# A change to a kernel

A Trainium2 kernel in Tile for eight cores. Each change is traced through the code before it is run; then its result is given, and at the end why.

## The inputs

From the reference program:

~~~python
D_MODEL = 1024
BATCH = 1
SEQ = 256
DEPTH = 2
CTX_LEN = 256
GRID_W = 64
N_MOD = 9
D_FF = 2816
EPS = 1e-6
A_HEADS = 4
A_HEAD_DIM = 128
A_WIDTH = A_HEADS * A_HEAD_DIM
MLSTM_CHUNK = 128
CONV_W = 3
B_GROUPS = 4
B_GROUP_DIM = 128
B_WIDTH = B_GROUPS * B_GROUP_DIM
SGU_CHUNK = 128
EVEN_IN = 4 * A_WIDTH + 4 * A_HEADS + 2 * B_WIDTH
EVEN_MIX = A_WIDTH + B_WIDTH
C_HEADS = 16
C_KV_HEADS = 4
C_GROUP = C_HEADS // C_KV_HEADS
C_HEAD_DIM = 64
WINDOW = 128
ATTN_BLOCK = 128
ODD_QKV = (C_HEADS + 2 * C_KV_HEADS) * C_HEAD_DIM
ROPE_BASE = 10000.0
N_EVEN = (DEPTH + 1) // 2
N_ODD = DEPTH // 2
kernel_name = 'hybrid_mlstm_sgu_swa_dit_block'
f32 = jnp.float32
_drawn_inputs = setup_float32
def setup_float32(seed: int = 0) -> dict:
    key = jax.random.key(0)
    ks = jax.random.split(key, 20)
    D = D_MODEL
    def nrm(k, shape, scale):
        return jax.random.normal(k, shape, jnp.float32) * scale
    is_forget = jnp.array([0.0, 1.0, 0.0, 1.0], jnp.float32)[:, None]
    forget_lin = jnp.linspace(3.0, 6.0, A_HEADS, dtype=jnp.float32)[None, :]
    return {
        'x': nrm(ks[0], (BATCH, SEQ, D), 1.0),
        'c': nrm(ks[1], (BATCH, D), 1.0),
        'ctx': nrm(ks[2], (BATCH, CTX_LEN, D), 1.0),
        'c_ctx': nrm(ks[3], (D,), 1.0),
        'ada_w': nrm(ks[4], (DEPTH, D, N_MOD * D), 0.5 * D ** -0.5),
        'ada_b': nrm(ks[5], (DEPTH, N_MOD * D), 0.02),
        'ffn_w_in': nrm(ks[6], (DEPTH, 2, D, 2 * D_FF), D ** -0.5),
        'ffn_w_out': nrm(ks[7], (DEPTH, 2, D_FF, D), D_FF ** -0.5),
        'even_w_in': nrm(ks[8], (N_EVEN, D, EVEN_IN), D ** -0.5),
        'even_w_out': nrm(ks[9], (N_EVEN, EVEN_MIX, D), EVEN_MIX ** -0.5),
        'mlstm_conv': nrm(ks[10], (N_EVEN, CONV_W, 2 * A_WIDTH), CONV_W ** -0.5),
        'mlstm_gate_b': is_forget * forget_lin + nrm(ks[11], (N_EVEN, 4, A_HEADS), 0.1),
        'mlstm_norm': 1.0 + nrm(ks[12], (N_EVEN, A_HEADS, A_HEAD_DIM), 0.05),
        'sgu_norm': 1.0 + nrm(ks[13], (N_EVEN, B_WIDTH), 0.05),
        'sgu_ws': nrm(ks[14], (N_EVEN, B_GROUPS, SGU_CHUNK, SGU_CHUNK), SGU_CHUNK ** -0.5),
        'sgu_b': 1.0 + nrm(ks[15], (N_EVEN, B_GROUPS, SGU_CHUNK), 0.1),
        'odd_w_qkv': nrm(ks[16], (N_ODD, D, ODD_QKV), D ** -0.5),
        'odd_w_out': nrm(ks[17], (N_ODD, C_HEADS * C_HEAD_DIM, D), (C_HEADS * C_HEAD_DIM) ** -0.5),
        'attn_sink': nrm(ks[18], (N_ODD, C_HEADS), 0.5),
        'final_norm': 1.0 + nrm(ks[19], (D,), 0.05),
    }
def setup_float32(seed=0):
    import zlib
    import numpy as np
    out = dict(_drawn_inputs(seed))
    spreads = {}
    factors = {'mlstm_norm': 8.0, 'sgu_norm': 7.518, 'sgu_b': 3.764, 'attn_sink': 40.877}
    for name, (base, spread) in spreads.items():
        noise = np.random.default_rng([zlib.crc32(name.encode()), seed]).standard_normal(out[name].shape)
        drawn = base * np.exp(spread * noise) if base else spread * noise
        out[name] = __import__('jax').numpy.asarray(drawn.astype(out[name].dtype))
    for name, factor in factors.items():
        out[name] = (out[name] * factor).astype(out[name].dtype)
    return out
def setup_inputs():
    return {k: jnp.asarray(v).astype(jnp.bfloat16) for k, v in setup_float32(0).items()}
~~~

## The kernel

This version passes the check below. Parts that the changes do not touch are left out, as marked.

~~~python
import numpy as np
import ml_dtypes
import concourse.bass as bass
from concourse import mybir
from contextlib import ExitStack
STOP = 6
BF = mybir.dt.bfloat16
F32 = mybir.dt.float32
AF = mybir.ActivationFunctionType
ALU = mybir.AluOpType
AX = mybir.AxisListType
NEGBIG = -1e30
EPS = 1e-6
GROUP = [list(range(8))]
MW = (128, 128, 96)
ALL8 = ("core_a", "core_b", "hbm")
SYNC = 0.16
def input_shard_spec():
    return {
        "ada_w": (None, ALL8, None),
        "c": (None, ALL8),
        "c_ctx": (ALL8,),
        "ffn_w_out": (None, None, ALL8, None),
        "odd_w_out": (None, ALL8, None),
    }
def _consts():
    P = 128
    p = np.arange(P)
    R, a = p // 16, p % 16
    ident = np.eye(P)
    sel16 = (a[:, None] == np.arange(16)[None]).astype(float)
    hh, aa = np.repeat(np.arange(4), 16), np.tile(np.arange(16), 4)
# ... lines 33 to 40 left out
    def eps_rows(n):
        v = np.float32(EPS * n)
        hi = np.float32(ml_dtypes.bfloat16(v))
        out = np.zeros((P, P), np.float32)
        out[0] = hi
        out[1] = v - hi
        return out
    early = np.concatenate([ident, sel16, eps_rows(1024)[:, 0:32]], 1)
    late = np.concatenate([sel_h, eps_rows(128), band0, band1, rotT], 1)
    t = np.arange(256)
# ... lines 51 to 71 left out
    f = lambda x: np.ascontiguousarray(x).astype(np.float32)
    return b(early), b(late), f(f32s), b(np.stack(core_b)), f(np.stack(core_f))
class Event:
    def __init__(self):
        self.t = None
class Bank:
    def __init__(self, tile):
        self.tile = tile
        self.free = 0.0
class Order:
    def __init__(self, banks):
        self.free = {}
        self.threads = []
        self.banks = [Bank(b) for b in banks]
        self.cur = None
        self.seq = 0
    def spawn(self, gen, at=None, prio=None):
        ev = Event()
        t = at if at is not None else (self.cur["t"] if self.cur else 0.0)
        pr = prio if prio is not None else (self.cur["prio"] if self.cur else 0)
        self.seq += 1
        th = dict(gen=gen, t=t, prio=pr, req=None, ev=ev, seq=self.seq)
        self._advance(th, None)
        return ev
    def _advance(self, th, val):
        prev, self.cur = self.cur, th
        try:
            th["req"] = th["gen"].send(val)
            if th not in self.threads:
                self.threads.append(th)
        except StopIteration:
            th["ev"].t = th["t"]
            if th in self.threads:
                self.threads.remove(th)
        self.cur = prev
    def rel(self, bank):
        bank.free = self.cur["t"]
        self.banks.append(bank)
    def run(self):
        while self.threads:
            best = None
            for th in self.threads:
                r = th["req"]
                if isinstance(r, Event):
                    if r.t is None:
                        continue
# ... lines 118 to 124 left out
                else:
                    st = th["t"] + r
                k = (st, th["prio"], th["seq"])
                if best is None or k < best[0]:
                    best = (k, th)
# ... lines 130 to 134 left out
            r = th["req"]
            if isinstance(r, Event):
                th["t"] = st
                self._advance(th, None)
# ... lines 139 to 150 left out
def dve(n):
    return ("dve", 0.07 + n * 1.04e-3)
def act(n):
    return ("act", 0.055 + n * 0.83e-3)
def pe(count, n, f=1):
    return ("pe", count * f * max(n / 2400.0, 0.027))
def kernel(tc, ins, outs):
    nc = tc.nc
    V, S, T, G, SP = nc.vector, nc.scalar, nc.tensor, nc.gpsimd, nc.sync
    c_early, c_late, c_f32, c_cb, c_cf = _consts()
    d_early = nc.inline_tensor(c_early, name="c_early")
    d_late = nc.inline_tensor(c_late, name="c_late")
    d_f32 = nc.inline_tensor(c_f32, name="c_f32")
    d_cb = nc.inline_tensor(c_cb, name="c_cb")
    d_cf = nc.inline_tensor(c_cf, name="c_cf")
    with ExitStack() as es:
        cp = es.enter_context(tc.sbuf_pool(name="cp", bufs=1))
        wp = es.enter_context(tc.sbuf_pool(name="wp", bufs=1))
        rp = es.enter_context(tc.sbuf_pool(name="rp", bufs=1))
        pp = es.enter_context(tc.psum_pool(name="pp", bufs=1))
        od = Order([pp.tile([128, 512], F32, name=f"bank{i}") for i in range(8)])
        spawn, rel = od.spawn, od.rel
        recv, names = {}, []
        def rbuf(key, shape, dt, share=None):
            recv[key] = recv[share] if share else rp.tile(shape, dt, name="rv_" + key)
            names.append(key)
        rbuf("m0A", [128, 8, 48], F32)
        rbuf("m0B", [128, 8, 96], F32)
        rbuf("m1A", None, None, "m0A")
        rbuf("m1B", None, None, "m0B")
        order = ["0f0", "0mx", "0f1", "1f0", "1mx", "1f1"]
        for s in (0, 1):
            for i, st in enumerate(order):
                if st == "1f1" and s == 0:
                    continue
                rbuf(f"ag{st}{s}", [128, 8, 256], BF, f"ag{order[i - 2]}{s}" if i >= 2 else None)
            rsl = ["0f0", "0f1", "1f0"] + (["1mx", "1f1"] if s else [])
            for i, st in enumerate(rsl):
                rbuf(f"rs{st}{s}", [128, 2, 1024], BF, f"rs{rsl[i - 1]}{s}" if i >= 1 else None)
            rbuf(f"ss{s}", [128, 8, 2], F32)
            rbuf(f"eh{s}", [128, 2, 128], BF)
            rbuf(f"eo{s}", [128, 8, 64], BF)
        rbuf("fin", [128, 2, 1024], BF, "rs0f00" if STOP == 6 else None)
        cc = es.enter_context(tc.collective(
            replica_groups=GROUP, shared_outs=[t_[:] for t_ in {id(v): v for v in recv.values()}.values()],
            sems=len(names)))
        sem = dict(zip(names, cc.sems))
        es.enter_context(tc.manual_schedule())
        pid = SP.partition_id()
        hd = pid // 2
        rl = pid % 2
        def xchg(key, src, dur=1.46, **kw):
            dst = recv[key][:]
            yield ("pool", 0.1)
            inc = cc.remote_dma_broadcast_einops(dst, src, remote_sem=sem[key], **kw)
            cc.wait_inc(sem[key], inc, acquire=[dst])
            yield 0.3
            yield ("dma", dur)
            yield 0.4
        AG = dict(repeat="R p f -> S p R f")
        def ct(name, shape, dt=F32):
            return cp.tile(shape, dt, name=name)
        early = ct("early", [128, 176], BF)
        ident, sel16, epsD = early[:, 0:128], early[:, 128:144], early[:, 144:176]
        cT = ct("cT", [128, 2], BF)
        rows = ct("rows", [16, 128], BF)
        brow = [ct(f"brow{l}", [72, 128], BF) for l in range(2)]
        late = ct("late", [128, 64 + 4 * 128], BF)
        selh, epsH, rotT = late[:, 0:64], late[:, 64:192], late[:, 448:576]
        band = [late[:, 192:320], late[:, 320:448]]
        cb = ct("cb", [128, 1024], BF)
        tri = cb[:, 0:512].rearrange("p (c t) -> p c t", c=2)
        neg = cb[:, 512:1024].rearrange("p (c t) -> p c t", c=2)
        cf = ct("cf", [128, 35])
        gsel = cf[:, 0:32].rearrange("p (g j) -> p g j", g=2)
        fl0, fl1 = cf[:, 32:33], cf[:, 33:34]
        bc = ct("bc", [128, 16 + 128 + 2], BF)
        wg16 = ct("wg16", [128, 8, 16], BF)
        wsr = ct("wsr", [128, 128], BF)
        cs = ct("cs", [128, 512])
        wqk = wp.tile([128, 8, 256], BF, name="wqk")
        wtm = wp.tile([128, 8, 256], BF, name="wtm")
        wog = wp.tile([128, 8, 128], BF, name="wog")
        woE = wp.tile([128, 8, 1024], BF, name="woE")
        woO = wp.tile([128, 1024], BF, name="woO")
        wv = wp.tile([128, 8, 64], BF, name="wv")
        wi_t = [wp.tile([128, 8, 2, 352], BF, name=f"wi{i}") for i in range(2)]
        wo_t = [wp.tile([128, 3, 1024], BF, name=f"wo{i}") for i in range(2)]
        ada_t = [wp.tile([128, 3072], BF, name=f"ada{i}") for i in range(3)]
        xo = [ct(f"xo{s}", [32, 1024], BF) for s in range(2)]
        ready = {}
        inflight = []
        def ev(name):
            return ready.setdefault(name, Event())
        def arrive(name, dur):
            yield ("dma", dur)
            yield 1.9
            if name:
                ev(name).t = od.cur["t"]
        def load(name, dst, src, mb, q=None, after=None):
            q = q or SP
            if after:
                yield ev(after)
            if q is SP and len(inflight) >= 3:
                yield inflight[-3][1]
            yield ("sp" if q is SP else "act", 0.42)
            ins_ = q.dma_start(out=dst, in_=src)
            if q is SP:
                if len(inflight) >= 3:
                    tc.add_manual_dep(ins_.ins, inflight[-3][0].ins.name, mybir.DependencyInfo(
                        mybir.DependencyClass.Sync, mybir.DependencyReason.DATA), reason="pace the loads")
                e = spawn(arrive(name, mb / 0.34), prio=9)
                inflight.append((ins_, e))
            else:
                spawn(arrive(name, mb / 0.34), prio=9)
        def kp_(ap):
            return ap.rearrange("(k p) f -> p k f", p=128)
        def load_w(l, j, after=None):
            i = (2 * l + j) % 2
            src = ins["ffn_w_in"][l, j]
            for g in range(2):
                yield from load(f"wi{l}{j}{g}", wi_t[i][:, :, g, :],
                                kp_(src[:, bass.ds(pid * 352 + g * 2816, 352)]), 0.72, after=after)
            so = ins["ffn_w_out"][l, j]
            yield from load(None, wo_t[i][:, 0:2, :], so[0:256, :].rearrange("(m p) d -> p m d", p=128), 0.52, after=after)
            yield from load(f"wo{l}{j}", wo_t[i][0:96, 2, :], so[256:352, :], 0.2)
        def load_ada(l, c, after=None):
            yield from load(f"ada{l}{c}", ada_t[c][:], ins["ada_w"][l][:, c * 3072:(c + 1) * 3072], 0.79, after=after)
        ew, ow = ins["even_w_in"][0], ins["odd_w_qkv"][0]
        def loads_sp():
            yield from load_ada(0, 0)
            for s, nm in ((0, "ctx"), (1, "x")):
                for t in range(2):
                    yield from load(f"xo{s}{t}", xo[s][t * 16:(t + 1) * 16, :],
                                    ins[nm][0, bass.ds(pid * 16 + t * 128, 16), :], 0.05)
            yield from load_w(0, 0)
            yield from load_ada(0, 1)
            yield from load_ada(0, 2)
            yield from load(None, wqk[:, :, 0:128], kp_(ew[:, bass.ds(hd * 128, 128)]), 0.4)
            yield from load("wqk", wqk[:, :, 128:256], kp_(ew[:, bass.ds(hd * 128 + 512, 128)]), 0.4)
            yield from load("wg16", wg16[:], kp_(ew[:, 2048:2064]), 0.2)
            yield from load("cf", cf[:], d_cf[bass.ds(pid, 1), :, :].rearrange("o p f -> p (o f)"), 0.05)
            yield from load("cb", cb[:], d_cb[bass.ds(pid, 1), :, :].rearrange("o p f -> p (o f)"), 0.26)
            yield from load(None, wtm[:, :, 0:128], kp_(ew[:, bass.ds(hd * 128 + 1024, 128)]), 0.4)
            yield from load("wtm", wtm[:, :, 128:256], kp_(ew[:, bass.ds(hd * 128 + rl * 512 + 2064, 128)]), 0.4)
            yield from load("wog", wog[:], kp_(ew[:, bass.ds(hd * 128 + 1536, 128)]), 0.4)
            for w in range(3):
                yield from load(None, rows[w * 2:w * 2 + 2, :],
                                ins["mlstm_conv"][0, w].rearrange("(j h p) -> j h p", j=2, h=4)[:, bass.ds(hd, 1), :].rearrange("j h p -> (j h) p"), 0.02)
            yield from load(None, rows[14:15, :], ins["sgu_norm"][0:1, bass.ds(hd * 128, 128)], 0.02)
            yield from load(None, rows[15:16, :], ins["mlstm_norm"][0, bass.ds(hd, 1), :], 0.02)
            yield from load(None, bc[:, 16:144], ins["sgu_b"][0, bass.ds(hd, 1), :].rearrange("a b -> (a b)").partition_broadcast(128), 0.05)
            yield from load("small", wsr[:], ins["sgu_ws"][0, bass.ds(hd, 1), :, :].rearrange("o p q -> p (o q)"), 0.05)
            for q in range(4):
                yield from load(f"woE{q}", woE[:, 2 * q:2 * q + 2, :],
                                ins["even_w_out"][0][q * 256:(q + 1) * 256, :].rearrange("(k p) d -> p k d", p=128), 0.52)
            yield from load_w(0, 1)
            for c in range(3):
                yield from load_ada(1, c, after=f"adafree{c}")
            yield from load("sink", bc[:, 144:146], ins["attn_sink"][0, bass.ds(pid * 2, 2)].partition_broadcast(128), 0.05)
            yield from load("cs", cs[:], d_f32[:, :], 0.26)
            yield from load_w(1, 0, after="wfree00")
            yield from load(None, wqk[:, :, 0:128], kp_(ow[:, bass.ds(pid * 128, 128)]), 0.4, after="wqkfree")
            yield from load("wqO", wqk[:, :, 128:192], kp_(ow[:, bass.ds(hd * 64 + 1024, 64)]), 0.4)
            yield from load("wv", wv[:], kp_(ow[:, bass.ds(hd * 64 + 1280, 64)]), 0.4)
            yield from load("woO", woO[:], ins["odd_w_out"][0], 0.26)
            yield from load_w(1, 1, after="wfree01")
        def loads_act():
            yield from load(None, cT[:, 0:1], ins["c_ctx"].rearrange("(p o) -> p o", o=1), 0.1, S)
            yield from load("cT", cT[:, 1:2], ins["c"][0].rearrange("(p o) -> p o", o=1), 0.1, S)
            yield from load("early", early[:], d_early[:, :], 0.05, S)
            yield from load("brow0", brow[0][:], ins["ada_b"][0].rearrange("(b p) -> b p", p=128), 0.03, S)
            yield from load("late", late[:], d_late[:, :], 0.15, S)
            yield from load("brow1", brow[1][:], ins["ada_b"][1].rearrange("(b p) -> b p", p=128), 0.03, S)
            yield from load("gb", bc[:, 0:16], ins["mlstm_gate_b"][0].rearrange("a b -> (a b)").partition_broadcast(128), 0.02, S)
            yield from load("fn", rows[6:14, :], ins["final_norm"].rearrange("(k p) -> k p", p=128), 0.02, S)
        onesD = ct("onesD", [128, 1], BF)
        G.memset(onesD[:], 1.0 / 1024)
        onesH = ct("onesH", [128, 1], BF)
        G.memset(onesH[:], 1.0 / 128)
        mhalf = ct("mhalf", [128, 2])
        G.memset(mhalf[:], -0.5)
        onesF = ct("onesF", [128, 128])
        G.memset(onesF[:], 1.0)
        identF = ct("identF", [128, 128])
        mod = [ct(f"mod{l}", [128, 9, 8, 2]) for l in range(2)]
        biasT = [ct(f"biasT{l}", [128, 9, 8]) for l in range(2)]
        sT = ct("sT", [128, 2], BF)
        E = {}
        h = [ct(f"h{s}", [128, 8, 32]) for s in range(2)]
        class Tiles:
            pass
        st_ = []
        for s in range(2):
            q = Tiles()
            q.sq = ct(f"sq{s}", [128, 256], BF)
            q.g1 = ct(f"g1{s}", [128, 8, 32])
            q.g2 = ct(f"g2{s}", [128, 8, 32])
            q.n = ct(f"n{s}", [128, 8, 32], BF)
            q.tmp = q.g2
            q.r32 = ct(f"r32{s}", [32, 1])
            q.act = ct(f"act{s}", [128, 3, 256], BF)
            q.th = [ct(f"th{s}{i}", [128, 256]) for i in range(2)]
            q.gg = [ct(f"gg{s}{i}", [128, 256]) for i in range(2)]
            q.ys = ct(f"ys{s}", [128, 2, 1024], BF)
            q.nat = ct(f"nat{s}", [128, 16, 128], BF)
            q.qr = ct(f"qr{s}", [128, 2, 258], BF)
            q.f512 = ct(f"f512{s}", [128, 512])
            q.qk = ct(f"qk{s}", [128, 2, 256], BF)
            q.vx = ct(f"vx{s}", [128, 2, 129], BF)
            q.W = ct(f"W{s}", [128, 2 + 2 * s, 256], BF)
            q.Sw = ct(f"Sw{s}", [128, 2 + 2 * s, 256], BF)
            q.ge = q.gg[0][:].rearrange("p (t c) -> p t c", t=2)
            q.sgx = q.th[1][:].rearrange("p (t c) -> p t c", t=2)
            q.mt = q.g1[:].rearrange("p d t -> p (d t)")
            q.tho = q.th[0]
            q.vg = ct(f"vg{s}", [128, 2, 128], BF)
            q.po = ct(f"po{s}", [128, 8, 2, 32], BF)
            q.hp = ct(f"hp{s}", [128, 2, 128], BF)
            q.sqh = ct(f"sqh{s}", [128, 128], BF)
            q.t1 = q.gg[1]
            q.rh = ct(f"rh{s}", [128, 1])
            q.mix = ct(f"mix{s}", [128, 8, 32], BF)
            q.sm = ct(f"sm{s}", [128, 40])
            st_.append(q)
            V.memset(q.qr[:, :, 0:1], 0.0)
            V.memset(q.qr[:, :, 257:258], 0.0)
            V.memset(q.vx[:, :, 128:129], 1.0)
        def init_h(s):
            yield ev("early")
            yield ev(f"xo{s}0")
            yield ev(f"xo{s}1")
            b = yield "bank"
            pt = b.tile
            yield pe(8, 32)
            for d in range(8):
                T.matmul(pt[:, d * 32:(d + 1) * 32], xo[s][:, d * 128:(d + 1) * 128], ident[0:32, 0:32],
                         start=True, stop=True)
            yield dve(256)
            V.tensor_copy(h[s][:], pt[:, 0:256].rearrange("p (d t) -> p d t", d=8))
            rel(b)
        def cond():
            yield ev("cT")
            tz, tz2 = ct("tz", [128, 2]), ct("tz2", [128, 2])
            yield act(2)
            S.activation(tz[:], cT[:], AF.Tanh, scale=0.5)
            yield dve(2)
            V.scalar_tensor_tensor(tz2[:], tz[:], 1.0, cT[:], ALU.add, ALU.mult)
            yield dve(2)
            V.tensor_scalar(sT[:], tz2[:], 0.5, None, ALU.mult)
            ev("sT").t = od.cur["t"]
        def bias_prep(l):
            yield ev(f"brow{l}")
            yield ev("early")
            b = yield "bank"
            pb = b.tile
            yield pe(1, 72)
            T.matmul(pb[:, 0:72], brow[l][:], ident[0:72, 0:72], start=True, stop=True)
            yield dve(72)
            V.tensor_copy(biasT[l][:].rearrange("p m d -> p (m d)"), pb[:, 0:72])
            rel(b)
            for m in (1, 4, 7):
                yield dve(8)
                V.tensor_scalar(biasT[l][:, m, :], biasT[l][:, m, :], 1.0, None, ALU.add)
            ev(f"bias{l}").t = od.cur["t"]
        def mod_part(l, part):
            key = f"m{l}{part}"
            chunks = (0,) if part == "A" else (1, 2)
            yield ev("sT")
            b = yield "bank"
            pm = b.tile
            ncol = 48 * len(chunks)
            for i, c in enumerate(chunks):
                yield ev(f"ada{l}{c}")
                yield pe(24, 2)
                for j in range(24):
                    o = 48 * i + 2 * j
                    T.matmul(pm[:, o:o + 2], ada_t[c][:, j * 128:(j + 1) * 128], sT[:], start=True, stop=True)
                ev(f"adafree{c}").t = od.cur["t"]
            ms = ct("ms_" + key, [128, ncol])
            yield dve(ncol)
# ... lines 432 to 434 left out
            m0, m1 = (0, 3) if part == "A" else (3, 9)
            dst = mod[l][:, m0:m1].rearrange("p m d s -> p (m d) s")
            red = ct("red_" + key, [128, ncol // 2, 2])
            yield dve(ncol * 8)
            V.tensor_reduce(red[:].rearrange("p b s -> p (b s)"), recv[key][:].rearrange("p r c -> p c r"), AX.X, ALU.add)
            yield ev(f"bias{l}")
            yield dve(ncol)
            V.tensor_tensor(dst, red[:], biasT[l][:, m0:m1].rearrange("p m d -> p (m d)").unsqueeze(2).broadcast_to(
                [128, 8 * (m1 - m0), 2]), ALU.add)
            for m in (2, 8):
                if m0 <= m < m1:
                    yield dve(16)
                    V.tensor_scalar(mod[l][:, m], mod[l][:, m], 0.25, None, ALU.mult)
            ev(key).t = od.cur["t"]
        def mcol(l, m, s):
            return mod[l][:, m, :, s].unsqueeze(2).broadcast_to([128, 8, 32])
        def ssq(s):
            q = st_[s]
# ... lines 453 to 455 left out
            yield pe(9, 1)
            T.matmul(b.tile[0:32, 0:1], epsD, onesD[:], start=True, stop=False)
            for d in range(8):
                T.matmul(b.tile[0:32, 0:1], q.sq[:, d * 32:(d + 1) * 32], onesD[:], start=False, stop=(d == 7))
# ... lines 460 to 462 left out
            G.tensor_tensor(q.r32[:], q.r32[:], mhalf[0:32, 0:1], ALU.pow)
            return b
        def norm_send(s, l, msh, msc, key):
            q = st_[s]
            yield ev(f"m{l}A" if msh == 0 else f"m{l}B")
            def scale():
                yield dve(256)
                V.tensor_tensor(q.g1[:], h[s][:], mcol(l, msc, s), ALU.mult)
            e = spawn(scale())
            b = yield from ssq(s)
            yield pe(1, 32, 4)
            T.matmul(b.tile[:, 64:96], q.r32[:].broadcast_to([32, 128]), identF[0:32, 0:32], start=True, stop=True)
            yield e
            yield dve(256)
# ... lines 477 to 481 left out
        def mov(key, k):
            return recv[key][:].rearrange("p r (k t a) -> p k t r a", k=8, t=2)[:, k]
        def movr(key, k):
            return recv[key][:, :, k * 32:(k + 1) * 32]
        def tra(ap):
            return ap.rearrange("p (t r a) -> p t r a", t=2, r=8)
        def natural(s, key):
            src = recv[key][:].rearrange("p r (c a) -> p c r a", c=16)
            for i in range(4):
                yield ("dve", 0.205)
                V.tensor_copy(st_[s].nat[:, 4 * i:4 * i + 4, :].rearrange("p c (r a) -> p c r a", r=8),
                              src[:, 4 * i:4 * i + 4])
        def reduce_back(s, key, m, l):
            rv = recv[key]
            b = yield "bank"
            pr = b.tile
            yield pe(16, 16)
            for t in range(2):
                for d in range(8):
                    o = d * 32 + t * 16
                    T.matmul(pr[:, o:o + 16], rv[:, t, d * 128:(d + 1) * 128], sel16, start=True, stop=True)
            yield from resid(s, l, m, b)
        def resid(s, l, m, b):
            q = st_[s]
            yield ev(f"m{l}A" if m == 2 else f"m{l}B")
            yield dve(256)
            V.tensor_tensor(q.tmp[:], b.tile[:, 0:256].rearrange("p (d t) -> p d t", d=8), mcol(l, m, s), ALU.mult)
            rel(b)
            yield dve(256)
            V.tensor_tensor(h[s][:], h[s][:], q.tmp[:], ALU.add)
        def evict(b, dst, i):
            if i % 2 == 0:
                yield act(512)
                S.copy(dst, b.tile[:])
            else:
                yield dve(512)
                V.tensor_copy(dst, b.tile[:])
            rel(b)
        def ffn(s, l, j):
            q = st_[s]
            key = f"ag{l}f{j}{s}"
            wi, wo = wi_t[(2 * l + j) % 2], wo_t[(2 * l + j) % 2]
            evs = []
            def post(m, b):
                mw = MW[m]
                pg = b.tile
                th, gg = q.th[m % 2], q.gg[m % 2]
                yield act(256)
                S.activation(th[0:mw, :], pg[0:mw, 0:256], AF.Tanh, scale=0.5)
                yield dve(256)
                V.scalar_tensor_tensor(gg[0:mw, :], th[0:mw, :], 1.0, pg[0:mw, 0:256], ALU.add, ALU.mult)
                yield dve(256)
                V.tensor_tensor(q.act[0:mw, m, :], gg[0:mw, :], pg[0:mw, 256:512], ALU.mult)
                rel(b)
            for m in range(3):
                mw = MW[m]
                b = yield "bank"
                for g in range(2):
                    yield ev(f"wi{l}{j}{g}")
                    yield pe(8, 256)
                    for k in range(8):
                        T.matmul(tra(b.tile[0:mw, g * 256:(g + 1) * 256]), wi[:, k, g, m * 128:m * 128 + mw],
                                 mov(key, k), start=(k == 0), stop=(k == 7))
                evs.append(spawn(post(m, b)))
            yield ev(f"wo{l}{j}")
            bs, evo = [], []
            def mm2(b, t, dh, ms):
                for m in ms:
                    mw = MW[m]
                    T.matmul(b.tile[:], q.act[0:mw, m, t * 128:(t + 1) * 128], wo[0:mw, m, dh * 512:(dh + 1) * 512],
                             start=(m == 0), stop=(m == 2))
# ... lines 553 to 560 left out
            for i in range(4):
                yield pe(1, 512)
                mm2(bs[i], i // 2, i % 2, (2,))
                evo.append(spawn(evict(bs[i], q.ys[:, i // 2, (i % 2) * 512:(i % 2 + 1) * 512], i)))
            if s == 1 or l == 1:
                ev(f"wfree{l}{j}").t = od.cur["t"]
            for e in evo:
                yield e
            yield from xchg(f"rs{l}f{j}{s}", q.ys[:], rearrange="R (S a) t d -> S (R a) t d", sizes={"a": 16})
            yield from reduce_back(s, f"rs{l}f{j}{s}", 2 if j == 0 else 8, l)
        def even_prep():
            for n_ in ("early", "fn", "small", "cf", "wg16", "gb", "cb"):
                yield ev(n_)
            b = yield "bank"
            pb = b.tile
            yield pe(2, 64)
            T.matmul(pb[:, 0:16], rows[:], ident[0:16, 0:16], start=True, stop=True)
            T.matmul(pb[:, 128:256], wsr[:], ident, start=True, stop=True)
            cols = ct("cols", [128, 16])
            yield dve(16)
# ... lines 581 to 606 left out
            for i in range(6):
                yield dve(64)
                V.tensor_scalar(dg[:, i, :], ident, cols[:, i:i + 1], None, ALU.mult)
            E["dg"] = dg
            nt = ct("ntri", [128, 2, 256])
# ... lines 612 to 623 left out
            yield dve(2)
            V.tensor_scalar(gr[:, 2:4], cf[:, 32:34], 0.5, None, ALU.mult)
            E["gr"], E["mh"], E["hf0"], E["hf1"] = gr[:, 0:1], gr[:, 1:2], gr[:, 2:3], gr[:, 3:4]
            sb = ct("sbB", [128, 128])
            yield dve(128)
            V.tensor_scalar(sb[:], bc[:, 16:144], fl1, None, ALU.mult)
            E["sb"] = sb
            ev("prep").t = od.cur["t"]
        def fn_prep():
            yield ev("fn")
            yield ev("prep")
            b = yield "bank"
            yield pe(1, 8)
            T.matmul(b.tile[:, 0:16], rows[:], ident[0:16, 0:16], start=True, stop=True)
            fnc = ct("fnc", [128, 8])
            yield dve(8)
            V.tensor_copy(fnc[:], b.tile[:, 6:14])
            rel(b)
            E["fn"] = fnc
            ev("fnc").t = od.cur["t"]
        def bcl(col):
            return col.broadcast_to([128, 128])
        def even(s):
            q, q0 = st_[s], st_[0]
# ... lines 648 to 655 left out
            def conv(bq):
# ... lines 657 to 669 left out
                rel(b)
                ev(f"qk{s}").t = od.cur["t"]
            def gates(bg):
                yield dve(4)
# ... lines 674 to 699 left out
                for t in range(2):
                    T.matmul(pb[:, 128 + t * 128:256 + t * 128], bcl(a_[:, t:t + 1]), identF[:], start=True, stop=True)
                row = pb[:, 128:384]
                init = NEGBIG
# ... lines 704 to 713 left out
                def side():
# ... lines 715 to 720 left out
                    if s == 0:
# ... lines 722 to 728 left out
                        V.tensor_scalar(acx, a_, gt, None, ALU.add)
                        ev("ctxg").t = od.cur["t"]
                    rel(b)
                es_ = spawn(side())
                b2 = yield "bank"
                for c in range(2):
                    yield ("pe", 0.55)
                    o = c * 256
                    T.matmul(b2.tile[:, o:o + 256], ident, E["ngT"][:, c, :], start=True, stop=False)
                    for t in range(2):
                        T.matmul(b2.tile[:, o + t * 128:o + (t + 1) * 128], bcl(nM[:, t:t + 1]), identF[:],
# ... lines 740 to 743 left out
                if s == 1:
                    b3 = yield "bank"
                    yield pe(2, 128, 4)
                    for t in range(2):
                        T.matmul(b3.tile[:, t * 128:(t + 1) * 128], bcl(nM[:, t:t + 1]), identF[:], start=True, stop=True)
                    for c in range(2):
                        yield act(256)
# ... lines 751 to 753 left out
            def vmix(bm):
                pm = bm.tile[:].rearrange("p (t f) -> p t f", t=2)
                yield act(256)
                S.copy(q.vx[:, :, 0:128], pm[:, :, 0:128])
                ev(f"vx{s}").t = od.cur["t"]
                g = pm[:, :, 128:256]
                yield act(256)
# ... lines 761 to 787 left out
                for t in range(2):
                    T.matmul(b.tile[:, t * 128:(t + 1) * 128], q.vg[:, t, :], E["ws"][:], start=True, stop=True)
                for t in range(2):
                    yield dve(128)
# ... lines 792 to 798 left out
            def og(bo):
                yield act(256)
                S.activation(q.tho[:], bo.tile[:, 0:256], AF.Tanh, scale=0.5)
                rel(bo)
                yield dve(256)
                V.tensor_scalar(q.po[:, :, 1, :], q.tho[:].rearrange("p (r t) -> p r t", r=8), 1.0, E["mh"],
                                ALU.add, ALU.mult)
            e_nat = spawn(natural(s, key))
            yield ev("prep")
            yield ev("wqk")
            bq = yield "bank"
            for j in range(2):
                yield pe(8, 256)
                for k in range(8):
                    T.matmul(tra(bq.tile[:, j * 256:(j + 1) * 256]), wqk[:, k, j * 128:(j + 1) * 128], mov(key, k),
                             start=(k == 0), stop=(k == 7))
            e_conv = spawn(conv(bq))
# ... lines 816 to 822 left out
            e_g = spawn(gates(bg))
            yield ev("wtm")
            bm = yield "bank"
            for t in range(2):
                yield pe(8, 256)
                for k in range(8):
                    T.matmul(bm.tile[:, t * 256:(t + 1) * 256], q.nat[:, 2 * k + t, :], wtm[:, k, :],
                             start=(k == 0), stop=(k == 7))
            e_v = spawn(vmix(bm))
            yield ev("wog")
            bo = yield "bank"
            yield pe(8, 256)
            for k in range(8):
                T.matmul(bo.tile[:, 0:256].rearrange("p (r t) -> p r t", r=8), wog[:, k, :], movr(key, k),
                         start=(k == 0), stop=(k == 7))
            if s == 1:
                ev("wqkfree").t = od.cur["t"]
            done["o"] = spawn(og(bo))
            yield e_conv
            yield e_g
            if s == 1:
                yield ev("qk0")
                yield ev("vx0")
            c0 = 0.25 * 128 ** -0.5
            for ks in range(s + 1):
                b = yield "bank"
                yield pe(2, 256)
                for c in range(2):
                    T.matmul(b.tile[:, c * 256:(c + 1) * 256], st_[ks].qk[:, 1, c * 128:(c + 1) * 128], q.qk[:, 0, :],
                             start=True, stop=True)
                yield dve(512)
                V.scalar_tensor_tensor(q.Sw[:, 2 * ks:2 * ks + 2, :].rearrange("p c t -> p (c t)"), b.tile[:], c0,
                                       q.W[:, 2 * ks:2 * ks + 2, :].rearrange("p c t -> p (c t)"), ALU.mult, ALU.mult)
                rel(b)
# ... lines 857 to 870 left out
            def ev1():
                yield act(128)
                S.mul(q.hp[:, 1, :], pn[:, 1, 0:128], dn[:, 1:2])
# ... lines 874 to 883 left out
            for t in range(2):
                T.matmul(ph[:, t * 64:(t + 1) * 64], recv[f"eh{s}"][:, t, :], selh, start=True, stop=True)
            def gate_out():
                yield e_v
                ro = recv[f"eo{s}"][:].rearrange("p (h r) (c t a) -> p h r c t a", r=2, c=2, t=2)
                uo = recv[f"eo{s}"][:].rearrange("p (h r) (c t) -> p h r c t", r=2, c=2)
                yield dve(128)
                V.tensor_tensor(q.mix[:, 4:8, :], uo[:, :, 0, 0, :], uo[:, :, 1, 0, :], ALU.mult)
                for t in range(2):
                    yield dve(64)
                    V.tensor_tensor(q.t1[:, t * 64:(t + 1) * 64].rearrange("p (h a) -> p h a", h=4),
                                    ph[:, t * 64:(t + 1) * 64].rearrange("p (h a) -> p h a", h=4),
                                    ro[:, :, 0, 1, t, :], ALU.mult)
# ... lines 897 to 899 left out
            yield pe(2, 1)
            T.matmul(ph[:, 256:257], epsH, onesH[:], start=True, stop=False)
            T.matmul(ph[:, 256:257], q.sqh[:], onesH[:], start=False, stop=True)
            yield dve(1)
            V.tensor_copy(q.rh[:], ph[:, 256:257])
            yield ("pool", 0.25)
            G.tensor_tensor(q.rh[:], q.rh[:], mhalf[:, 0:1], ALU.pow)
            yield pe(1, 128, 4)
            T.matmul(ph[:, 384:512], bcl(q.rh[:, 0:1]), identF[:], start=True, stop=True)
            yield e_go
            yield dve(128)
# ... lines 911 to 923 left out
        O = {}
        wq = wqk
        def odd_prep():
            yield ev("sink")
            sk = ct("sk", [128, 4])
            yield dve(2)
            V.tensor_copy(sk[:, 0:2], bc[:, 144:146])
            yield dve(2)
            V.tensor_scalar(sk[:, 2:4], bc[:, 144:146], -1.0, None, ALU.mult)
            O["sk"] = sk
            yield ev("wqO")
            yield dve(256)
            V.tensor_copy(wq[:, :, 192:256], wq[:, :, 128:192])
            ev("wqO2").t = od.cur["t"]
        kTc = ct("kTc", [128, 256], BF)
        v1 = [ct(f"v1_{s}", [128, 2, 64], BF) for s in range(2)]
        def odd_v(s, key):
            yield from natural(s, key)
            yield ev("wv")
            b = yield "bank"
            yield pe(16, 64)
# ... lines 945 to 952 left out
        def odd_kv_ctx():
            key = "ag1mx0"
            spawn(odd_v(0, key))
            yield ev("wqO2")
            b = yield "bank"
            yield pe(8, 256)
            for k in range(8):
                T.matmul(tra(b.tile[:, 0:256]), wq[:, k, 128:256], mov(key, k), start=(k == 0), stop=(k == 7))
            yield act(256)
            S.copy(kTc[:], b.tile[:, 0:256])
            rel(b)
            ev("kTc").t = od.cur["t"]
        def odd_attn():
# ... lines 966 to 1002 left out
            def unit(t, j):
# ... lines 1004 to 1019 left out
                P_ = ct(f"P_{u}", [128, 512], BF)
# ... lines 1021 to 1036 left out
                PT = ct(f"PT{u}", [128, 512], BF)
# ... lines 1038 to 1074 left out
            def tr():
                yield ev("fnc")
                yield dve(256)
                V.tensor_tensor(fb[:], h[1][:], E["fn"][:].unsqueeze(2).broadcast_to([128, 8, 32]), ALU.mult)
                for hf in range(2):
                    b = yield "bank"
                    bs.append(b)
                    yield pe(4, 128)
                    for d in range(4):
                        T.matmul(b.tile[0:32, d * 128:(d + 1) * 128], fb[:, hf * 4 + d, :], ident, start=True, stop=True)
# ... lines 1085 to 1120 left out
        def ident_f():
            yield ev("early")
            yield dve(64)
            V.tensor_copy(identF[:], ident)
        spawn(loads_sp(), prio=5)
        spawn(loads_act(), prio=5)
        spawn(ident_f())
        spawn(cond(), prio=2)
        spawn(bias_prep(0), prio=3)
        spawn(mod_part(0, "A"), prio=2)
        spawn(stream(0), prio=0)
        spawn(stream(1), prio=1)
        spawn(mod_part(0, "B"), prio=2)
        spawn(even_prep(), prio=4)
        spawn(fn_prep(), prio=4)
        spawn(bias_prep(1), prio=4)
        spawn(mod_part(1, "A"), prio=4)
        spawn(mod_part(1, "B"), prio=4)
        spawn(odd_prep(), prio=4)
        od.run()
~~~

## The check

Each version is built for the chip and then run in the instruction-level simulator with its race detector on. The run must end, and the outputs must be finite and agree with the reference within bounds. A version can fail by a data race, a semaphore race, a deadlock, NaN or inf, wrong values, a read of memory that it has not written, or a refusal by the build. The simulator fills memory that was never written with NaN and refuses most reads of bytes that still belong to an earlier tile. Tile gives a tile its slot at its first write; tiles of one tag take their slots in the order in which the code first writes them, while other ready work may be reordered; a deadlock over slots is found when the kernel is built. The race detector takes semaphore waits and drains, with what follows from them, as order. Queue order serves between TensorE's matmuls and transposes, except in the row-tile case below; on another engine it does not order a compute instruction's write after an earlier compute instruction's read, whatever the distance. It also counts as data races, when nothing orders them, two engines on one PSUM bank and 32-partition quadrant, reads included; two matmuls from different row tiles of one tiling mode into one bank and quadrant; and two Pool instructions in which different Q7 cores both read or both write the same 16 partitions, the cores being counted from each operand's start partition. A wait on an engine's compute instruction covers its earlier compute instructions. Most reads of SBUF or PSUM bytes last written under another tensor's name are refused, padding included.

## Change 1, to the kernel above

~~~diff
--- before.py
+++ after.py
@@ -196,17 +196,20 @@
             sems=len(names)))
         sem = dict(zip(names, cc.sems))
         es.enter_context(tc.manual_schedule())
-        pid = SP.partition_id()
-        hd = pid // 2
-        rl = pid % 2
         def xchg(key, src, dur=1.46, **kw):
             dst = recv[key][:]
             yield ("pool", 0.1)
             inc = cc.remote_dma_broadcast_einops(dst, src, remote_sem=sem[key], **kw)
             cc.wait_inc(sem[key], inc, acquire=[dst])
+            sent[key] = G.nop()
+            ev("sent_" + key).t = od.cur["t"]
             yield 0.3
             yield ("dma", dur)
             yield 0.4
+        sent = {}
+        ready = {}
+        def ev(name):
+            return ready.setdefault(name, Event())
         AG = dict(repeat="R p f -> S p R f")
         def ct(name, shape, dt=F32):
             return cp.tile(shape, dt, name=name)
@@ -237,63 +240,72 @@
         wi_t = [wp.tile([128, 8, 2, 352], BF, name=f"wi{i}") for i in range(2)]
         wo_t = [wp.tile([128, 3, 1024], BF, name=f"wo{i}") for i in range(2)]
         ada_t = [wp.tile([128, 3072], BF, name=f"ada{i}") for i in range(3)]
-        xo = [ct(f"xo{s}", [32, 1024], BF) for s in range(2)]
-        ready = {}
+        ys_t = [ct(f"ys{s}", [128, 2, 1024], BF) for s in range(2)]
         inflight = []
-        def ev(name):
-            return ready.setdefault(name, Event())
         def arrive(name, dur):
             yield ("dma", dur)
             yield 1.9
             if name:
                 ev(name).t = od.cur["t"]
-        def load(name, dst, src, mb, q=None, after=None):
+        def after_of(ins_, dep):
+            tc.add_manual_dep(ins_.ins, dep.ins.name, mybir.DependencyInfo(
+                mybir.DependencyClass.Sync, mybir.DependencyReason.DATA), reason="pace the loads")
+        def load(name, dst, src, mb, q=None, after=None, hold=None):
             q = q or SP
             if after:
                 yield ev(after)
+            if hold:
+                yield ev("sent_" + hold)
             if q is SP and len(inflight) >= 3:
                 yield inflight[-3][1]
             yield ("sp" if q is SP else "act", 0.42)
             ins_ = q.dma_start(out=dst, in_=src)
+            if hold:
+                after_of(ins_, sent[hold])
             if q is SP:
                 if len(inflight) >= 3:
-                    tc.add_manual_dep(ins_.ins, inflight[-3][0].ins.name, mybir.DependencyInfo(
-                        mybir.DependencyClass.Sync, mybir.DependencyReason.DATA), reason="pace the loads")
+                    after_of(ins_, inflight[-3][0])
                 e = spawn(arrive(name, mb / 0.34), prio=9)
                 inflight.append((ins_, e))
             else:
                 spawn(arrive(name, mb / 0.34), prio=9)
         def kp_(ap):
             return ap.rearrange("(k p) f -> p k f", p=128)
-        def load_w(l, j, after=None):
+        def load_wi(l, j, g, after=None, hold=None):
+            yield from load(f"wi{l}{j}{g}", wi_t[(2 * l + j) % 2][:, :, g, :],
+                            kp_(ins["ffn_w_in"][l, j][:, bass.ds(pid * 352 + g * 2816, 352)]), 0.72, after=after, hold=hold)
+        def load_wo(l, j, after=None, hold=None):
             i = (2 * l + j) % 2
-            src = ins["ffn_w_in"][l, j]
-            for g in range(2):
-                yield from load(f"wi{l}{j}{g}", wi_t[i][:, :, g, :],
-                                kp_(src[:, bass.ds(pid * 352 + g * 2816, 352)]), 0.72, after=after)
             so = ins["ffn_w_out"][l, j]
-            yield from load(None, wo_t[i][:, 0:2, :], so[0:256, :].rearrange("(m p) d -> p m d", p=128), 0.52, after=after)
+            yield from load(None, wo_t[i][:, 0:2, :], so[0:256, :].rearrange("(m p) d -> p m d", p=128), 0.52, after=after, hold=hold)
             yield from load(f"wo{l}{j}", wo_t[i][0:96, 2, :], so[256:352, :], 0.2)
-        def load_ada(l, c, after=None):
-            yield from load(f"ada{l}{c}", ada_t[c][:], ins["ada_w"][l][:, c * 3072:(c + 1) * 3072], 0.79, after=after)
+        def load_ada(l, c, after=None, hold=None):
+            yield from load(f"ada{l}{c}", ada_t[c][:], ins["ada_w"][l][:, c * 3072:(c + 1) * 3072], 0.79, after=after, hold=hold)
+        def even_w(w, c0, off, name, hold=None):
+            yield from load(name, w[:, :, c0:c0 + 128], kp_(ins["even_w_in"][0][:, bass.ds(off, 128)]), 0.49, hold=hold)
         ew, ow = ins["even_w_in"][0], ins["odd_w_qkv"][0]
+        SP.dma_start(out=ada_t[0][:], in_=ins["ada_w"][0][:, 0:3072])
+        pid = SP.partition_id()
+        hd = pid // 2
+        rl = pid % 2
         def loads_sp():
-            yield from load_ada(0, 0)
+            spawn(arrive("ada00", 2.35), prio=9)
+            yield 1.2
             for s, nm in ((0, "ctx"), (1, "x")):
-                for t in range(2):
-                    yield from load(f"xo{s}{t}", xo[s][t * 16:(t + 1) * 16, :],
-                                    ins[nm][0, bass.ds(pid * 16 + t * 128, 16), :], 0.05)
-            yield from load_w(0, 0)
+                yield from load(f"xo{s}", ys_t[s][0:16, :, :],
+                                ins[nm][0].rearrange("(t q) d -> q t d", t=2)[bass.ds(pid * 16, 16), :, :], 0.06)
+            yield from load_wi(0, 0, 0)
+            yield from load_wi(0, 0, 1, hold="m0A")
             yield from load_ada(0, 1)
+            yield from load_wo(0, 0, hold="ag0f01")
             yield from load_ada(0, 2)
-            yield from load(None, wqk[:, :, 0:128], kp_(ew[:, bass.ds(hd * 128, 128)]), 0.4)
-            yield from load("wqk", wqk[:, :, 128:256], kp_(ew[:, bass.ds(hd * 128 + 512, 128)]), 0.4)
+            yield from even_w(wqk, 0, hd * 128, None)
+            yield from even_w(wqk, 128, hd * 128 + 512, "wqk", hold="m0B")
             yield from load("wg16", wg16[:], kp_(ew[:, 2048:2064]), 0.2)
-            yield from load("cf", cf[:], d_cf[bass.ds(pid, 1), :, :].rearrange("o p f -> p (o f)"), 0.05)
+            yield from load("cf", cf[:], d_cf[bass.ds(pid, 1), :, :].rearrange("o p f -> p (o f)"), 0.02)
             yield from load("cb", cb[:], d_cb[bass.ds(pid, 1), :, :].rearrange("o p f -> p (o f)"), 0.26)
-            yield from load(None, wtm[:, :, 0:128], kp_(ew[:, bass.ds(hd * 128 + 1024, 128)]), 0.4)
-            yield from load("wtm", wtm[:, :, 128:256], kp_(ew[:, bass.ds(hd * 128 + rl * 512 + 2064, 128)]), 0.4)
-            yield from load("wog", wog[:], kp_(ew[:, bass.ds(hd * 128 + 1536, 128)]), 0.4)
+            yield from even_w(wtm, 0, hd * 128 + 1024, None, hold="rs0f00")
+            yield from even_w(wtm, 128, hd * 128 + rl * 512 + 2064, "wtm")
             for w in range(3):
                 yield from load(None, rows[w * 2:w * 2 + 2, :],
                                 ins["mlstm_conv"][0, w].rearrange("(j h p) -> j h p", j=2, h=4)[:, bass.ds(hd, 1), :].rearrange("j h p -> (j h) p"), 0.02)
@@ -301,24 +313,32 @@
             yield from load(None, rows[15:16, :], ins["mlstm_norm"][0, bass.ds(hd, 1), :], 0.02)
             yield from load(None, bc[:, 16:144], ins["sgu_b"][0, bass.ds(hd, 1), :].rearrange("a b -> (a b)").partition_broadcast(128), 0.05)
             yield from load("small", wsr[:], ins["sgu_ws"][0, bass.ds(hd, 1), :, :].rearrange("o p q -> p (o q)"), 0.05)
+            yield from even_w(wog, 0, hd * 128 + 1536, "wog")
             for q in range(4):
                 yield from load(f"woE{q}", woE[:, 2 * q:2 * q + 2, :],
                                 ins["even_w_out"][0][q * 256:(q + 1) * 256, :].rearrange("(k p) d -> p k d", p=128), 0.52)
-            yield from load_w(0, 1)
+            for g in range(2):
+                yield from load_wi(0, 1, g)
+            yield from load_wo(0, 1)
             for c in range(3):
                 yield from load_ada(1, c, after=f"adafree{c}")
             yield from load("sink", bc[:, 144:146], ins["attn_sink"][0, bass.ds(pid * 2, 2)].partition_broadcast(128), 0.05)
             yield from load("cs", cs[:], d_f32[:, :], 0.26)
-            yield from load_w(1, 0, after="wfree00")
-            yield from load(None, wqk[:, :, 0:128], kp_(ow[:, bass.ds(pid * 128, 128)]), 0.4, after="wqkfree")
+            yield from load("woO", woO[:], ins["odd_w_out"][0], 0.26)
+            yield from load("wv", wv[:], kp_(ow[:, bass.ds(hd * 64 + 1280, 64)]), 0.4)
+            for g in range(2):
+                yield from load_wi(1, 0, g, after="wfree00")
+            yield from load_wo(1, 0)
+            yield from load(None, wqk[:, :, 0:128], kp_(ow[:, bass.ds(pid * 128, 128)]), 0.49, after="wqkfree")
             yield from load("wqO", wqk[:, :, 128:192], kp_(ow[:, bass.ds(hd * 64 + 1024, 64)]), 0.4)
-            yield from load("wv", wv[:], kp_(ow[:, bass.ds(hd * 64 + 1280, 64)]), 0.4)
-            yield from load("woO", woO[:], ins["odd_w_out"][0], 0.26)
-            yield from load_w(1, 1, after="wfree01")
+            for g in range(2):
+                yield from load_wi(1, 1, g, after="wfree01")
+            yield from load_wo(1, 1)
         def loads_act():
-            yield from load(None, cT[:, 0:1], ins["c_ctx"].rearrange("(p o) -> p o", o=1), 0.1, S)
-            yield from load("cT", cT[:, 1:2], ins["c"][0].rearrange("(p o) -> p o", o=1), 0.1, S)
+            yield from load(None, cT[:, 0:1], ins["c_ctx"].rearrange("(p o) -> p o", o=1), 0.02, S)
+            yield from load("cT", cT[:, 1:2], ins["c"][0].rearrange("(p o) -> p o", o=1), 0.02, S)
             yield from load("early", early[:], d_early[:, :], 0.05, S)
+            yield ev("sT")
             yield from load("brow0", brow[0][:], ins["ada_b"][0].rearrange("(b p) -> b p", p=128), 0.03, S)
             yield from load("late", late[:], d_late[:, :], 0.15, S)
             yield from load("brow1", brow[1][:], ins["ada_b"][1].rearrange("(b p) -> b p", p=128), 0.03, S)
@@ -352,7 +372,7 @@
             q.act = ct(f"act{s}", [128, 3, 256], BF)
             q.th = [ct(f"th{s}{i}", [128, 256]) for i in range(2)]
             q.gg = [ct(f"gg{s}{i}", [128, 256]) for i in range(2)]
-            q.ys = ct(f"ys{s}", [128, 2, 1024], BF)
+            q.ys = ys_t[s]
             q.nat = ct(f"nat{s}", [128, 16, 128], BF)
             q.qr = ct(f"qr{s}", [128, 2, 258], BF)
             q.f512 = ct(f"f512{s}", [128, 512])
@@ -378,14 +398,14 @@
             V.memset(q.vx[:, :, 128:129], 1.0)
         def init_h(s):
             yield ev("early")
-            yield ev(f"xo{s}0")
-            yield ev(f"xo{s}1")
+            yield ev(f"xo{s}")
             b = yield "bank"
             pt = b.tile
-            yield pe(8, 32)
+            yield pe(16, 16)
             for d in range(8):
-                T.matmul(pt[:, d * 32:(d + 1) * 32], xo[s][:, d * 128:(d + 1) * 128], ident[0:32, 0:32],
-                         start=True, stop=True)
+                for t in range(2):
+                    T.matmul(pt[:, d * 32 + t * 16:d * 32 + (t + 1) * 16], ys_t[s][0:16, t, d * 128:(d + 1) * 128],
+                             ident[0:16, 0:16], start=True, stop=True)
             yield dve(256)
             V.tensor_copy(h[s][:], pt[:, 0:256].rearrange("p (d t) -> p d t", d=8))
             rel(b)
~~~

### Trace

**Step 1. Hunks in order.**
- Hunk 1: `pid`, `hd`, `rl` leave the top. `xchg` gains `sent[key] = G.nop()` and sets the event `sent_<key>`. `sent`, `ready`, `ev` move up.
- Hunk 2: the two `xo` tiles go and `ys_t` is made there (name `ys{s}`, [128, 2, 1024] bf16). `load` gains `hold`. `load_w` splits into `load_wi` and `load_wo`; `even_w` is new. The first `ada_t[0]` DMA is issued directly, then `pid` is read. The order of `loads_sp` changes, with holds on m0A, ag0f01, m0B and rs0f00.
- Hunk 3: `wog` moves after `small`, `load_w` calls are expanded, `woO` and `wv` move earlier, and `loads_act` gains `yield ev("sT")`.
- Hunk 4: `q.ys = ys_t[s]`.
- Hunk 5: `init_h` reads `ys_t[s][0:16, t, ...]`, with 16 matmuls instead of 8.

Partly or wholly left out: `stream`, `norm_send`, `mod_part` lines 432–434, and `run`. The verdict does not guess at them.

**Step 2. Names used before they exist?**
`xchg` mentions `sent` and `ev`, defined just below it, but its body runs only once threads are spawned at the end. `load_wi` and `even_w` take `pid` or an offset when called, also after `pid = SP.partition_id()`. Between the old place of `pid` and the new one, the printed lines contain only tile allocations and function definitions. `ys_t` uses `ct`, which is defined above it. The name `ys{s}` is allocated once, since the line in the stream loop becomes `q.ys = ys_t[s]`. No name is unbound.

**Step 3. The x load and its shape.**
`ins[nm][0]` is [256, 1024]. `"(t q) d -> q t d", t=2` gives [128, 2, 1024], where (q, t) is row t*128+q. `bass.ds(pid * 16, 16)` gives [16, 2, 1024], the shape of `ys_t[s][0:16, :, :]`. For pid 0, partition 0 gets rows 0 and 128; for pid 3, partition 5 gets rows 53 and 181; for pid 7, partition 15 gets rows 127 and 255. The old code put row `pid*16 + t*128 + a` on partition t*16+a, so the same rows arrive. On the SBUF side dim 0 steps one partition and later dims stay inside the row, as the Trainium skill's SBUF page requires of partition addressing.

**Step 4. `init_h` arithmetic.**
For d=0, t=0 the stationary operand is [16, 128] on partitions 0–15 and the moving operand is `ident[0:16, 0:16]`; the output is [128, 16] at columns 0–15, holding element d*128+p of token a on partition p. For d=3, t=1 it is columns 112–127. For d=7, t=1 it is columns 240–255. All 256 columns are written before `V.tensor_copy(h[s][:], pt[:, 0:256]...)`. The layout d*32 + t*16 + a is the old one and matches `reduce_back`, whose `o = d * 32 + t * 16`.

Could 16 `start=True` matmuls in one bank spoil each other? The Trainium skill's PSUM page says that such a start clears status bits and not data; every matmul here is a group of one, so nothing later accumulates. Both operands start at partition 0, so all 16 are in the same row tile. The values stand.

**Step 5. Sharing `ys` with the FFN output.**
Does `evict` write `q.ys` while `init_h` still reads it? The order of code is DMA into `ys`, PE read, copy to `h[s]`, norm, exchange, FFN matmuls, `evict`. The eviction reads PSUM written by later TensorE matmuls, and `init_h`'s matmuls precede these in the same queue, where matmuls complete in order. A wait on the FFN matmul therefore covers the `init_h` reads, quite apart from Tile's own tracking on the same tile.

Is anything unwritten sent? `xchg(..., q.ys[:])` sends 128 partitions, and the four evictions cover t in {0,1} by two halves of 512 on all 128. They are awaited by `for e in evo: yield e`, so the stale x rows are overwritten first.

**Step 6. The direct ada load.**
`SP.dma_start(out=ada_t[0][:], ...)` precedes every reader. `spawn(arrive("ada00", 2.35))` sets the event that `mod_part(0, "A")` yields on. That event only sequences emission; the real wait comes from the tile dependency on `ada_t[0]`. The DMA is not in `inflight`, so pacing starts with `xo0`; the `len(inflight) >= 3` tests guard `[-3]`. `yield 1.2` is a bare number, which the passing `xchg` also yields (`yield 0.3`).

**Step 7. Do the holds form a cycle?**
Each held load waits on an exchange; does any of those exchanges need a load at or after the held one?
- `wi001` holds on m0A: this needs `ada00` (issued), `sT` from `cT` on the ACT queue. Neither is behind the hold.
- `wo00` holds on ag0f01: this needs `xo1`, `early`, mod A, `bias0` from `brow0`. `xo1` precedes it; the ACT queue has no hold.
- The second `wqk` half holds on m0B: this needs `ada01` and `ada02`, both earlier.
- The first `wtm` half holds on rs0f00: this needs `wi000`, `wi001`, `wo00`, all earlier, plus ag0f00.

The keys match: `rbuf(f"ag{st}{s}")` with st `0f0`, s=1 gives `ag0f01`, and `rs0f00` is f"rs{l}f{j}{s}". `brow0` now follows `yield ev("sT")`, and `cond` needs only `cT`, loaded first. On the chip side `after_of(ins_, sent[hold])` runs after the event, so `sent[hold]` exists, and each edge points to an instruction already emitted. A sequence whose waits all point backwards cannot close a cycle within a core. Across cores the program is the same, so all hold at the same exchange after having sent their part.

**Step 8. The Pool nop.**
It has no operand and writes no memory. Its neighbours are `cc.wait_inc` before and the next Pool instruction after. The PSUM page warns that a nop's increment does not signal completion of earlier engine work. Does any data rest on it? The edge serves `reason="pace the loads"`; the targets `wi_t[0]`, `wo_t[0]`, `wqk`, `wtm` are at their first fill, with no earlier reader, and consumers depend on the DMA. An early nop would only loosen pacing. Whether the builder accepts a synced edge to a nop is not shown; nothing printed refuses it.

**Step 9. Refilled weights.**
`load_wo(1, 0)` has no `after`, but `load_wi(1, 0, 0, after="wfree00")` precedes it in one generator, so it is emitted after stream 1's last reads of `wo_t[0]`. The same holds for `load_wo(1, 1)` behind `wfree01`. `wqO` follows the `wqkfree` load. `woO` and `wv` have one fill each in their own tiles, so moving them earlier overwrites nothing. The offsets of `even_w` are unchanged (hd*128, +512, +1024, hd*128+rl*512+2064, +1536).

**Step 10. Reused receive buffers.**
m1A and m1B share m0A and m0B. Could the new order send them sooner, before a peer has reduced? The `ada1` loads still come after `woE` and both halves of `load_wi(0, 1)`, now behind the chain of holds through rs0f00. A received ag0f0 part means that its sender has used m0A. For m1B the guard is the receipt of ag0mx, whose emission place depends on simulated times; about 14 MB of paced loads lie before `ada12`, roughly 40 us, so the order is unlikely to flip. This is not fully closed, as `stream` and `run` are unseen.

**Step 11. Weighing.**
SBUF shrinks by the two `xo` tiles. No definite fault was found. The riskiest new access is x in `ys_t`, closed by the same-tile dependency and by four full evictions before the send. Residual doubt lies in the nop edge and the m1B reuse. The forecast is that the version should pass.

Verdict before the run: it passes the check (chance of passing: 84 in 100).

### Result

The version passed the check.

## Why change 1 passed

A near version read memory that it had not written, or went out of bounds:

~~~text
concourse.bass_interp.WorkerFailure: Worker process crashed during simulation: 1 (exit code 1), 3 (exit code 1), 4 (exit code 1), 5 (exit code 1), 6 (exit code 1), 7 (exit code 1), 8 (exit code 1)
Worker 1 raised ValueError: xo0_158: access pattern [[16384, 2], [1, 16384]] at element offset 0, with 2-byte elements, spans bytes [0, 32768) of each partition, counted from the tensor's first byte there, but the tensor's bytes there are [0, 2048). On trn2 a run past the end does not wrap into the next partition: it lands on whatever is allocated after the tensor in the same one. Keep the access inside the tensor, or allocate one tensor that covers the whole range
[cut]
~~~

From that version to this one:

~~~diff
--- before.py
+++ after.py
@@ -241,5 +241,5 @@
         wo_t = [wp.tile([128, 3, 1024], BF, name=f"wo{i}") for i in range(2)]
         ada_t = [wp.tile([128, 3072], BF, name=f"ada{i}") for i in range(3)]
-        xo = [ct(f"xo{s}", [32, 1024], BF) for s in range(2)]
+        ys_t = [ct(f"ys{s}", [128, 2, 1024], BF) for s in range(2)]
         inflight = []
         def arrive(name, dur):
@@ -293,6 +293,6 @@
             yield 1.2
             for s, nm in ((0, "ctx"), (1, "x")):
-                yield from load(f"xo{s}", xo[s][:].rearrange("(t a) d -> t a d", t=2),
-                                ins[nm][0].rearrange("(t q) d -> t q d", t=2)[:, bass.ds(pid * 16, 16), :], 0.06)
+                yield from load(f"xo{s}", ys_t[s][0:16, :, :],
+                                ins[nm][0].rearrange("(t q) d -> q t d", t=2)[bass.ds(pid * 16, 16), :, :], 0.06)
             yield from load_wi(0, 0, 0)
             yield from load_wi(0, 0, 1, hold="m0A")
@@ -373,5 +373,5 @@
             q.th = [ct(f"th{s}{i}", [128, 256]) for i in range(2)]
             q.gg = [ct(f"gg{s}{i}", [128, 256]) for i in range(2)]
-            q.ys = ct(f"ys{s}", [128, 2, 1024], BF)
+            q.ys = ys_t[s]
             q.nat = ct(f"nat{s}", [128, 16, 128], BF)
             q.qr = ct(f"qr{s}", [128, 2, 258], BF)
@@ -402,8 +402,9 @@
             b = yield "bank"
             pt = b.tile
-            yield pe(8, 32)
+            yield pe(16, 16)
             for d in range(8):
-                T.matmul(pt[:, d * 32:(d + 1) * 32], xo[s][:, d * 128:(d + 1) * 128], ident[0:32, 0:32],
-                         start=True, stop=True)
+                for t in range(2):
+                    T.matmul(pt[:, d * 32 + t * 16:d * 32 + (t + 1) * 16], ys_t[s][0:16, t, d * 128:(d + 1) * 128],
+                             ident[0:16, 0:16], start=True, stop=True)
             yield dve(256)
             V.tensor_copy(h[s][:], pt[:, 0:256].rearrange("p (d t) -> p d t", d=8))
~~~

The likeliest break was the merged load of x. One DMA now brings both 16-row halves of a stream, where the kernel before the change used two, each into `xo[s][t * 16:(t + 1) * 16, :]`.

The rule is on the Trainium skill's SBUF and DMA pages: partitions come from dim 0 alone, and later steps run on inside the same partition. The message repeats the second half.

The near version broke it with `xo[s][:].rearrange("(t a) d -> t a d", t=2)`. There t leads, with a step of 16 × 1024 = 16384 elements. The dims a and d merge into `[1, 16384]`, so a would have to step whole partitions. That is 32768 bytes per partition in a tile `[32, 1024]` of bf16 that has 2048, the spans the message gives.

In this version the destination is `ys_t[s][0:16, :, :]`: dim 0 is 16 partitions with a step of one row, and t and d stay within 4096 bytes of that row. The source turns to match with `"(t q) d -> q t d"`. `init_h` reads `ys_t[s][0:16, t, ...]` in 16 matmuls, which fill all 256 columns.

The DMA page reports, as measured on trn2, that data for a destination like the near version's lands in unrelated SBUF bytes. The near version itself was not run on a chip.

The trace in hindsight. The forecast was right, and step 3 decided it: dim 0 steps one partition and later dims stay in the row.

Four false details:
- Step 1, "`sent`, `ready`, `ev` move up": only `ready` and `ev` move; `sent` is new.
- Step 2, "contain only tile allocations and function definitions": `inflight = []`, views such as `gsel` and the first `SP.dma_start` also stand there; none uses `pid`.
- Step 8, "Its neighbours are `cc.wait_inc` before": by default that call executes nothing, so the nop follows the broadcast itself.
- Step 10, "about 14 MB of paced loads": the printed sizes before `ada12` sum to 12.81, or 13.60 with the unpaced `ada00`; 12.81 / 0.34 is 37.7 us.

The pass settles that the builder takes the nop edge. Step 10's m1B reuse leaned on the left-out `stream` and the partly left-out `run`; only the simulator cleared it.

To carry over. When several small DMAs into SBUF are merged into one, write out the destination's dims and check that only dim 0 steps partitions and that the rest fits in one partition's row of the tile. Then check that the source and every reader follow the new layout.
